# Start-up reordered: parameter transposes in two batches, first weight and modulation loads re-paced across queues, matmul streams grouped per output bank

A Trainium2 kernel in raw Bass, reviewed for correctness before it was run.

## The reference

~~~python
import jax, jax.numpy as jnp
from jax import lax
import numpy as np
D_MODEL = 1024
BATCH = 1
SEQ = 512
DEPTH = 2
CTX_LEN = 256
GRID_W = 64
N_MIXERS = 2
N_CONV_LAYERS = (DEPTH + 1) // 2
N_RET_LAYERS = DEPTH // 2
CONV_WIDTH = 31
RET_HEADS = 4
RET_DK = D_MODEL // RET_HEADS
RET_DV = D_MODEL // RET_HEADS
RET_QK = RET_HEADS * RET_DK
RET_V = RET_HEADS * RET_DV
RET_IN = 2 * RET_QK + 3 * RET_V
RET_CHUNK = 128
FFN_DIM = ((8 * D_MODEL // 3 + 127) // 128) * 128
FFN_CONV_WIDTH = 3
ROPE_BASE = 10000.0
NORM_EPS = 1e-6
GN_EPS = 1e-5
kernel_name = "hybrid_conformer_retention_dit"
def rmsnorm(x, g):
    x32 = x.astype(jnp.float32)
    y = x32 * lax.rsqrt(jnp.mean(x32 * x32, axis=-1, keepdims=True) + NORM_EPS)
    return (y * g.astype(jnp.float32)).astype(x.dtype)
def layernorm(x, g, b):
    x32 = x.astype(jnp.float32)
    mu = jnp.mean(x32, axis=-1, keepdims=True)
    var = jnp.mean(jnp.square(x32 - mu), axis=-1, keepdims=True)
    y = (x32 - mu) * lax.rsqrt(var + NORM_EPS) * g.astype(jnp.float32) + b.astype(jnp.float32)
    return y.astype(x.dtype)
def modulate(h, shift, scale):
    return h * (1 + scale) + shift
def dwconv(x, w, b):
    k = w.shape[0]
    y = lax.conv_general_dilated(x, w[:, None, :], window_strides=(1,), padding=[(k // 2, k // 2)],
                                 dimension_numbers=("NWC", "WIO", "NWC"),
                                 feature_group_count=x.shape[-1])
    return y + b
def conv_module(h, pw1_w, pw1_b, dw_w, dw_b, ln_g, ln_b, pw2_w, pw2_b):
    z = h @ pw1_w + pw1_b
    a, g = jnp.split(z, 2, axis=-1)
    u = a * jax.nn.sigmoid(g)
    u = dwconv(u, dw_w, dw_b)
    u = jax.nn.silu(layernorm(u, ln_g, ln_b))
    return u @ pw2_w + pw2_b
def conv_ffn(h, w_in, dw_w, dw_b, w_out):
    z = h @ w_in
    u, g = z[..., :FFN_DIM], z[..., FFN_DIM:]
    g = dwconv(g, dw_w, dw_b)
    return (u * jax.nn.silu(g)) @ w_out
def rope_1d(t, pos):
    half = t.shape[-1] // 2
    freqs = ROPE_BASE ** (-jnp.arange(half, dtype=jnp.float32) / half)
    ang = pos[:, None] * freqs[None, :]
    cos = jnp.cos(ang)[None, :, None, :]
    sin = jnp.sin(ang)[None, :, None, :]
    t1, t2 = t[..., :half], t[..., half:]
    return jnp.concatenate([t1 * cos - t2 * sin, t1 * sin + t2 * cos], axis=-1)
def rope_2d(t, row_pos, col_pos):
    half = t.shape[-1] // 2
    t32 = t.astype(jnp.float32)
    out = jnp.concatenate([rope_1d(t32[..., :half], row_pos), rope_1d(t32[..., half:], col_pos)], axis=-1)
    return out.astype(t.dtype)
def chunk_retention(q, k, v, log_gamma, s0):
    b, l, h, _ = q.shape
    n_chunks = l // RET_CHUNK
    def to_chunks(t):
        return t.astype(jnp.float32).reshape(b, n_chunks, RET_CHUNK, h, -1).transpose(1, 0, 3, 2, 4)
    idx = jnp.arange(RET_CHUNK, dtype=jnp.float32)
    diff = idx[:, None] - idx[None, :]
    dmask = jnp.where(diff[None] >= 0, jnp.exp(jnp.maximum(diff, 0.0)[None] * log_gamma[:, None, None]), 0.0)
    xi = jnp.exp((idx + 1.0)[None, :] * log_gamma[:, None])[:, :, None]
    zeta = jnp.exp((RET_CHUNK - 1.0 - idx)[None, :] * log_gamma[:, None])[:, :, None]
    g_chunk = jnp.exp(RET_CHUNK * log_gamma)[:, None, None]
    def step(s, qkv):
        qc, kc, vc = qkv
        scores = jnp.einsum("bhid,bhjd->bhij", qc, kc) * dmask
        o = jnp.einsum("bhij,bhjv->bhiv", scores, vc) + jnp.einsum("bhid,bhdv->bhiv", qc, s) * xi
        s = g_chunk * s + jnp.einsum("bhjd,bhjv->bhdv", kc * zeta, vc)
        return s, o
    s_final, o = lax.scan(step, s0, (to_chunks(q), to_chunks(k), to_chunks(v)))
    o = o.transpose(1, 0, 3, 2, 4).reshape(b, l, h, -1)
    return o, s_final
def retention_project(h, w_in):
    b, l, _ = h.shape
    z = h @ w_in
    q = z[..., :RET_QK].reshape(b, l, RET_HEADS, RET_DK)
    k = z[..., RET_QK:2 * RET_QK].reshape(b, l, RET_HEADS, RET_DK) * (RET_DK ** -0.5)
    v = z[..., 2 * RET_QK:2 * RET_QK + RET_V].reshape(b, l, RET_HEADS, RET_DV)
    g_f = z[..., 2 * RET_QK + RET_V:2 * RET_QK + 2 * RET_V]
    g_b = z[..., 2 * RET_QK + 2 * RET_V:]
    return q, k, v, g_f, g_b
def head_groupnorm(o, g):
    b, l, _, _ = o.shape
    mu = jnp.mean(o, axis=-1, keepdims=True)
    var = jnp.mean(jnp.square(o - mu), axis=-1, keepdims=True)
    y = (o - mu) * lax.rsqrt(var + GN_EPS)
    return y.reshape(b, l, RET_V) * g.astype(jnp.float32)
def retention_output(o_f, o_b, g_f, g_b, gn_f, gn_b, w_out):
    y = (jax.nn.silu(g_f.astype(jnp.float32)) * head_groupnorm(o_f, gn_f)
         + jax.nn.silu(g_b.astype(jnp.float32)) * head_groupnorm(o_b, gn_b))
    return y.astype(w_out.dtype) @ w_out
def retention_mixer(h, hc, w_in, w_out, a_f, a_b, gn_f, gn_b, row_pos, col_pos, with_ctx_out):
    lg_f = -jnp.exp(a_f.astype(jnp.float32))
    lg_b = -jnp.exp(a_b.astype(jnp.float32))
    qc, kc, vc, gcf, gcb = retention_project(hc, w_in)
    s0 = jnp.zeros((hc.shape[0], RET_HEADS, RET_DK, RET_DV), jnp.float32)
    oc_f, sc_f = chunk_retention(qc, kc, vc, lg_f, s0)
    oc_b, sc_b = chunk_retention(qc[:, ::-1], kc[:, ::-1], vc[:, ::-1], lg_b, s0)
    q, k, v, gf, gb = retention_project(h, w_in)
    q = rope_2d(q, row_pos, col_pos)
    k = rope_2d(k, row_pos, col_pos)
    o_f, _ = chunk_retention(q, k, v, lg_f, sc_f)
    o_b, _ = chunk_retention(q[:, ::-1], k[:, ::-1], v[:, ::-1], lg_b, sc_b)
    y = retention_output(o_f, o_b[:, ::-1], gf, gb, gn_f, gn_b, w_out)
    yc = retention_output(oc_f, oc_b[:, ::-1], gcf, gcb, gn_f, gn_b, w_out) if with_ctx_out else None
    return y, yc
def setup_inputs(seed: int = 0) -> dict:
    key = jax.random.key(seed)
    ks = jax.random.split(key, 32)
    f32 = jnp.float32
    d, f = D_MODEL, FFN_DIM
    na, nb = N_CONV_LAYERS, N_RET_LAYERS
    def nrm(k, shape, scale):
        return jax.random.normal(k, shape, f32) * scale
    base_decay = jnp.asarray(np.log(-np.log(1.0 - 2.0 ** (-5.0 - np.arange(RET_HEADS)))), dtype=f32)
    return {
        "x": nrm(ks[0], (BATCH, SEQ, d), 1.0),
        "c": nrm(ks[1], (BATCH, d), 1.0),
        "ctx": nrm(ks[2], (BATCH, CTX_LEN, d), 1.0),
        "c_ctx": nrm(ks[3], (d,), 1.0),
        "ada_w": nrm(ks[4], (DEPTH, d, 6 * d), 0.5 * d ** -0.5),
        "ada_b": nrm(ks[5], (DEPTH, 6 * d), 0.01),
        "norm1_g": 1.0 + nrm(ks[6], (DEPTH, d), 0.02),
        "norm2_g": 1.0 + nrm(ks[7], (DEPTH, d), 0.02),
        "conv_pw1_w": nrm(ks[8], (na, d, 2 * d), d ** -0.5),
        "conv_pw1_b": nrm(ks[9], (na, 2 * d), 0.01),
        "conv_dw_w": nrm(ks[10], (na, CONV_WIDTH, d), CONV_WIDTH ** -0.5),
        "conv_dw_b": nrm(ks[11], (na, d), 0.01),
        "conv_ln_g": 1.0 + nrm(ks[12], (na, d), 0.02),
        "conv_ln_b": nrm(ks[13], (na, d), 0.01),
        "conv_pw2_w": nrm(ks[14], (na, d, d), d ** -0.5),
        "conv_pw2_b": nrm(ks[15], (na, d), 0.01),
        "ret_w_in": nrm(ks[16], (nb, d, RET_IN), d ** -0.5),
        "ret_w_out": nrm(ks[17], (nb, RET_V, d), RET_V ** -0.5),
        "ret_decay_f": base_decay[None, :] + nrm(ks[18], (nb, RET_HEADS), 0.01),
        "ret_decay_b": base_decay[None, :] + nrm(ks[19], (nb, RET_HEADS), 0.01),
        "ret_gn_f": 1.0 + nrm(ks[20], (nb, RET_V), 0.02),
        "ret_gn_b": 1.0 + nrm(ks[21], (nb, RET_V), 0.02),
        "ffn_w_in": nrm(ks[22], (DEPTH, d, 2 * f), d ** -0.5),
        "ffn_dw_w": nrm(ks[23], (DEPTH, FFN_CONV_WIDTH, f), FFN_CONV_WIDTH ** -0.5),
        "ffn_dw_b": nrm(ks[24], (DEPTH, f), 0.01),
        "ffn_w_out": nrm(ks[25], (DEPTH, f, d), f ** -0.5),
        "final_g": 1.0 + nrm(ks[26], (d,), 0.02),
    }
def reference(x, c, ctx, c_ctx, ada_w, ada_b, norm1_g, norm2_g,
              conv_pw1_w, conv_pw1_b, conv_dw_w, conv_dw_b, conv_ln_g, conv_ln_b, conv_pw2_w, conv_pw2_b,
              ret_w_in, ret_w_out, ret_decay_f, ret_decay_b, ret_gn_f, ret_gn_b,
              ffn_w_in, ffn_dw_w, ffn_dw_b, ffn_w_out, final_g):
    seq_len = x.shape[1]
    rows = seq_len // GRID_W
    row_pos = jnp.repeat(jnp.arange(rows, dtype=jnp.float32), GRID_W)
    col_pos = jnp.tile(jnp.arange(GRID_W, dtype=jnp.float32), rows)
    silu_c = jax.nn.silu(c)
    silu_cc = jax.nn.silu(c_ctx)
    hctx = ctx
    for i in range(DEPTH):
        last = i == DEPTH - 1
        j = i // N_MIXERS
        mod_x = (silu_c @ ada_w[i] + ada_b[i])[:, None, :]
        mod_c = (silu_cc @ ada_w[i] + ada_b[i])[None, None, :]
        sx1, cx1, gx1, sx2, cx2, gx2 = jnp.split(mod_x, 6, axis=-1)
        sc1, cc1, gc1, sc2, cc2, gc2 = jnp.split(mod_c, 6, axis=-1)
        hx = modulate(rmsnorm(x, norm1_g[i]), sx1, cx1)
        hc = modulate(rmsnorm(hctx, norm1_g[i]), sc1, cc1)
        if i % N_MIXERS == 0:
            conv_args = (conv_pw1_w[j], conv_pw1_b[j], conv_dw_w[j], conv_dw_b[j],
                         conv_ln_g[j], conv_ln_b[j], conv_pw2_w[j], conv_pw2_b[j])
            yx = conv_module(hx, *conv_args)
            yc = None if last else conv_module(hc, *conv_args)
        else:
            yx, yc = retention_mixer(hx, hc, ret_w_in[j], ret_w_out[j], ret_decay_f[j], ret_decay_b[j],
                                     ret_gn_f[j], ret_gn_b[j], row_pos, col_pos, not last)
        x = x + gx1 * yx
        hx = modulate(rmsnorm(x, norm2_g[i]), sx2, cx2)
        x = x + gx2 * conv_ffn(hx, ffn_w_in[i], ffn_dw_w[i], ffn_dw_b[i], ffn_w_out[i])
        if not last:
            hctx = hctx + gc1 * yc
            hc = modulate(rmsnorm(hctx, norm2_g[i]), sc2, cc2)
            hctx = hctx + gc2 * conv_ffn(hc, ffn_w_in[i], ffn_dw_w[i], ffn_dw_b[i], ffn_w_out[i])
    return rmsnorm(x, final_g)
_drawn_inputs = setup_inputs
def setup_inputs(seed=0):
    import zlib
    import numpy as np
    out = dict(_drawn_inputs(seed))
    spreads = {}
    factors = {'ada_b': 2.978,
     'norm1_g': 5.068,
     'norm2_g': 6.264,
     'conv_pw1_b': 8.0,
     'conv_dw_b': 8.0,
     'conv_ln_g': 8.0,
     'conv_ln_b': 8.0,
     'conv_pw2_b': 8.0,
     'ret_gn_f': 8.0,
     'ret_gn_b': 8.0,
     'ffn_dw_b': 8.0,
     'final_g': 2.792}
    for name, (base, spread) in spreads.items():
        noise = np.random.default_rng([zlib.crc32(name.encode()), seed]).standard_normal(out[name].shape)
        drawn = base * np.exp(spread * noise) if base else spread * noise
        out[name] = __import__('jax').numpy.asarray(drawn.astype(out[name].dtype))
    for name, factor in factors.items():
        out[name] = (out[name] * factor).astype(out[name].dtype)
    return out
~~~

## The kernel before

This version passed the check below.

Parts that the change does not touch are left out, as marked.

~~~python
from contextlib import ExitStack
import concourse.bass as bass
from concourse import mybir
F32 = mybir.dt.float32
F32R = mybir.dt.float32r
ALU = mybir.AluOpType
ACT = mybir.ActivationFunctionType
ds = bass.ds
P = 128
D = 1024
KT = D // P
LAT, CTX = 512, 256
TOK = LAT + CTX
LT, CT = LAT // P, CTX // P
PART = CTX
DEPTH = 2
F = ((8 * D // 3 + 127) // 128) * 128
FT = F // P
TAPS = 31
PAD = TAPS // 2
CTX_PAD = PAD + LAT + PAD
PADW = CTX_PAD + CTX + PAD
CTX_OUT = LAT + PAD
OUTW = CTX_OUT + CTX
HEADS, DH = 4, 256
GRID_W = 64
ROWS = LAT // GRID_W
NORM_EPS, GN_EPS = 1e-6, 1e-5
CHUNKS = [FT - 16, 8, 8]
RING = 4
PW1, PW2 = 0, KT
FFN0 = PW2 + KT // 2
FFN_BLOCKS = FT + 4 * len(CHUNKS)
RET = FFN0 + FFN_BLOCKS
RET_OUT = RET + 5 * HEADS
FFN1 = RET_OUT + KT // 2
BLOCKS = FFN1 + FFN_BLOCKS
UNITS = 2 * BLOCKS
NORM_PARTS = [0, 3, 3, 3, 2, 2]
PARTS_BEFORE = [sum(NORM_PARTS[:n]) for n in range(7)]
FULL = KT // 2
OUT_BANK = [0, 1, 2, 3]
def tail_uses(parts):
    return FULL + (KT - FULL) * parts
S_XT = 0
S_PW1 = S_XT + 12
S_LN = S_PW1 + 2 * KT
S_PW2 = S_LN + 2
S_FFN0 = S_PW2 + 3 * KT
S_FFN = FT + KT * (len(CHUNKS) - 1)
S_RET = S_FFN0 + S_FFN + tail_uses(3)
HEAD_USES = 8
S_RET_OUT = S_RET + HEAD_USES * HEADS
S_FFN1 = S_RET_OUT + tail_uses(2)
S_OUT = S_FFN1 + S_FFN + tail_uses(2)
X_FFN0 = 3 * KT
X_RET_OUT = X_FFN0 + 2 * KT + tail_uses(3)
X_FFN1 = X_RET_OUT + tail_uses(2)
SQ_BEFORE = {2: 0, 3: 3 * KT, 4: 3 * KT + tail_uses(3), 5: 3 * KT + tail_uses(3) + tail_uses(2)}
ADDS_BEFORE = {2: 0, 3: 3 * (KT - 1), 4: 3 * (KT - 1) + tail_uses(3) - 1, 5: 3 * (KT - 1) + tail_uses(3) + tail_uses(2) - 2}
PARTS_DONE = {2: 0, 3: 2 * KT, 4: 2 * KT + 8, 5: 2 * KT + 12}
TAIL_TILES = [[], [0, 1, 2], [3, 4, 5], [6, 7]]
LN_TILES = [[0, 1], [2, 3], [4, 5], [6, 7]]
# ... lines 64 to 74 left out
ADA_B = 0
NORM1, NORM2 = 96, 112
PW1_B, DW_B, LN_G, LN_B, PW2_B, FFN_DW_B, FINAL_G, C_COL = 128, 144, 152, 160, 168, 176, 220, 228
DW_W = 256
FFN_DW_W = 512
GROUP = 4
FIRST_GROUPS = [0, 2, 1, 3]
DVE_TAPS = 19
ACT_TAPS = TAPS - DVE_TAPS
PROD_RING = 4
def backbone(nc, x, c, ctx_tok, c_ctx, ada_w, ada_b, norm1_g, norm2_g, pw1_w, pw1_b, dw_w, dw_b, ln_g, ln_b,
             pw2_w, pw2_b, ret_w_in, ret_w_out, decay_f, decay_b, gn_f, gn_b, ffn_w_in, ffn_dw_w, ffn_dw_b,
             ffn_w_out, final_g, eye, ages, tri_low, tri_up, rope_row, rope_col, token_cols, out):
    with ExitStack() as stack:
        def sb(name, shape, dt=F32, where=stack):
            return where.enter_context(nc.sbuf_tensor(name, shape, dt))
        def sem(name):
            return stack.enter_context(nc.semaphore(name))
        X = sb("X", [P, KT, TOK])
# ... lines 94 to 133 left out
        with ExitStack() as ph:
# ... lines 135 to 138 left out
            V = sb("V", [P, LT, DH], F32, ph)
# ... lines 140 to 150 left out
        def ada_row(m):
            if isinstance(m, int) and m < 4:
                return rstd[:, 0:GROUP * P]
            beside = not isinstance(m, int) or m <= 20
            return flat_tmp[:, 2 * TOK - GROUP * P:] if beside else ada_row0[:]
        ada_tail = w_raw[:, 2:4, :].rearrange("p s n -> p (s n)").rearrange("p (k n) -> p k n", n=GROUP * P)
# ... lines 157 to 167 left out
        xin = conv[:, :, :].rearrange("p a b -> p (a b)")[:, 0:6 * D].rearrange("p (t d) -> p t d", t=6)
        prow = tmp[:, :, :].rearrange("p a b -> p (a b)")[:, 0:768].rearrange("p (a b) -> p a b", b=P)
        otok = conv[:, :, :].rearrange("p a b -> p (a b)")[:, 0:LT * D].rearrange("p (t d) -> p t d", t=LT)
        ps = stack.enter_context(nc.psum_tensor("ps", [P, 8, 512], F32))
        rstd_rows = ps[:, 4:6, :].rearrange("p a b -> p (a b)")[:, 0:TOK]
        tap_acc = ps[:, 3:5, :].rearrange("p a b -> p (a b)")[:, 0:OUTW]
        raw_ready = [sem(f"raw_ready{r}") for r in range(RING)]
        hi_ready = sem("hi_ready")
        lo_ready = sem("lo_ready")
        unit_done = sem("unit_done")
        slot_read = [sem("slot_read0"), sem("slot_read1")]
        par_rows = sem("par_rows")
        consts_in = sem("consts_in")
        eye_in = sem("eye_in")
        ages_in = sem("ages_in")
        tokens_in = [sem("tokens_in0"), sem("tokens_in1"), sem("tokens_in2")]
        ada_first_in = [sem(f"ada_first_in{g}") for g in range(4)]
        part_done = sem("part_done")
        stat_sq = sem("stat_sq")
        stat_used = sem("stat_used")
        filled = sem("filled")
        par_T = sem("par_T")
        par_ready = sem("par_ready")
        silu_c_ready = sem("silu_c_ready")
        ada_in = [sem("ada_in0"), sem("ada_in1")]
        ada_done = sem("ada_done")
        ada_row_ready = sem("ada_row_ready")
        ada_T = sem("ada_T")
# ... lines 196 to 254 left out
        LATS, CTXS = slice(0, LAT), slice(LAT, TOK)
        FIRST_CTX = [ps[:, 2, 0:CTX], ps[:, 6, 0:CTX]]
# ... lines 257 to 260 left out
        def stat_bank(norm, t):
            bank = (1, 4, 5)[t] if norm < 2 else 6 + (PARTS_BEFORE[norm] + t) % 2
            return ps[:, bank, 0:PART]
        def modulation_of(norm, t):
            return (0 if norm < 3 else 1), (0 if norm in (0, 3) else 1), t // 2
# ... lines 266 to 276 left out
        block = stack.enter_context(nc.Block())
        def load_first(eng, m, half):
            rows = slice(half * D // 2, (half + 1) * D // 2)
            g = FIRST_GROUPS[m]
            eng.dma_start(ada_first[m][half], ada_w[0][rows, g * GROUP * P:(g + 1) * GROUP * P]
                          .rearrange("(k p) n -> p k n", p=P)).then_inc(ada_first_in[m], 16)
        @block.sync
        def _(sp):
            for n, (lo, rows, src) in enumerate([
                    (0, 96, ada_b.rearrange("l (t p) -> (l t) p", p=P)),
                    (NORM1, 16, norm1_g.rearrange("l (t p) -> (l t) p", p=P)),
                    (NORM2, 16, norm2_g.rearrange("l (t p) -> (l t) p", p=P)),
                    (PW1_B, 16, pw1_b.rearrange("l (t p) -> (l t) p", p=P)),
                    (DW_B, 8, dw_b.rearrange("l (t p) -> (l t) p", p=P)),
                    (LN_G, 8, ln_g.rearrange("l (t p) -> (l t) p", p=P)),
                    (LN_B, 8, ln_b.rearrange("l (t p) -> (l t) p", p=P)),
                    (PW2_B, 8, pw2_b.rearrange("l (t p) -> (l t) p", p=P)),
                    (FFN_DW_B, 44, ffn_dw_b.rearrange("l (t p) -> (l t) p", p=P)),
                    (FINAL_G, 8, final_g.rearrange("(t p) -> t p", p=P)),
                    (C_COL, 8, c.rearrange("b (t p) -> (b t) p", p=P)),
                    (C_COL + 8, 8, c_ctx.rearrange("(t p) -> t p", p=P)),
                    (DW_W, 128, dw_w[0].rearrange("k (t p) -> (k t) p", p=P)[0:128]),
                    (DW_W + 128, 120, dw_w[0].rearrange("k (t p) -> (k t) p", p=P)[128:248]),
                    (FFN_DW_W, 66, ffn_dw_w[0].rearrange("k (t p) -> (k t) p", p=P)),
                    (FFN_DW_W + 128, 66, ffn_dw_w[1].rearrange("k (t p) -> (k t) p", p=P))]):
                r0 = lo % P
                sp.dma_start(prow[r0:r0 + rows, lo // P, :], src).then_inc(par_rows, 16)
                if n == 0:
                    sp.dma_start(ident[:], eye).then_inc(eye_in, 16)
            for dst, src in ((rrow[:], rope_row), (rcol[:], rope_col), (tcol[:], token_cols),
                             (decay_log[:, 0:HEADS], decay_f.to_broadcast([P, HEADS])),
                             (decay_log[:, HEADS:], decay_b.to_broadcast([P, HEADS]))):
                sp.dma_start(dst, src).then_inc(consts_in, 16)
            def load(unit, r, src):
                if not (isinstance(unit, int) and unit < RING):
                    sp.wait_ge(lo_ready, unit - (RING - 1))
                k = src.shape[0] // P
                sp.dma_start(w_raw[:, r, 0:k * P].rearrange("p (k n) -> p k n", n=P),
                             src.rearrange("(k p) n -> p k n", p=P)).then_inc(raw_ready[r], 16)
            def load_pairs(first, w, half, n):
                def body(i):
                    for q in range(2):
                        for h in range(2):
                            load(2 * first + 4 * i + 2 * q + h, 2 * q + h,
                                 w[:, ds(i * (2 * P) + (q * P + h * half), P)])
                with sp.Fori(0, n // 2) as i:
                    body(i)
            def load_cols(first, w, n):
                with sp.Fori(0, n // 2) as i:
                    for u in range(4):
                        load(2 * first + 4 * i + u, u, w[:, ds(i * (4 * P) + u * P, P)])
# ... lines 328 to 340 left out
                    col = (unit - 2 * KT) * P
                    load(unit, unit % RING, pw2_w[0][:, col:col + P])
            def load_group(m):
                layer, g = (m % 2, m // 2 - 2 + (4 if m % 2 == 0 else 0)) if m < 20 else (1, m - 12)
                for half in range(2):
                    sp.wait_ge(ada_done, 2 * m - 1 + half)
                    rows = slice(half * D // 2, (half + 1) * D // 2)
                    sp.dma_start(ada[:, half], ada_w[layer][rows, g * GROUP * P:(g + 1) * GROUP * P]
                                 .rearrange("(k p) n -> p k n", p=P)).then_inc(ada_in[half], 16)
            for t in range(2):
                sp.wait_ge(tokens_in[t], 32)
            load_conv(0)
            load_conv(1)
            for half in range(2):
                sp.wait_ge(ada_done, 1 + half)
                load_first(sp, 3, half)
            sp.wait_ge(ada_done, 6)
            load_conv(2)
            load_conv(3)
            load_group(4)
            for b in range(KT + 2):
                load_conv(2 * b + 4)
                load_conv(2 * b + 5)
                for m in (2 * b + 5, 2 * b + 6):
                    if m < 24:
# ... lines 366 to 374 left out
            for t in range(2):
                for jj in range(KT // 2):
                    n = 4 * t + jj
                    sp.wait_ge(slot_read[n % 2], (S_OUT + n) // 2 + 1)
                    cols = slice(2 * jj * P, 2 * (jj + 1) * P)
                    sp.dma_start(out[0].rearrange("(t p) d -> p t d", p=P)[:, 2 * t:2 * t + 2, cols],
                                 otok[:, 2 * t:2 * t + 2, cols]).then_inc(stored, 16)
            sp.wait_ge(stored, 16 * KT)
        @block.gpsimd
        def _(pool):
            nc.gpsimd.memset(mean_of[:], 1.0 / D).then_inc(filled, 1)
            nc.gpsimd.memset(eps[:, 0:1], NORM_EPS).then_inc(filled, 1)
            nc.gpsimd.memset(eps[:, 1:2], GN_EPS).then_inc(filled, 1)
            nc.gpsimd.memset(silu_c[:], 0.0).then_inc(filled, 1)
            pool.wait_ge(tokens_in[0], 32)
            for m in range(3):
                for half in range(2):
                    load_first(pool, m, half)
            for b in range(KT):
                row = conv[:, b, 0:OUTW]
                for n in range(1, ACT_TAPS):
                    at = (ACT_TAPS - 1) * b + n - 1
                    pool.wait_ge(prod_ready, ACT_TAPS * b + n + 1)
                    if at:
                        pool.wait_ge(prod_added, at)
                    nc.gpsimd.tensor_tensor(row, row, prod[:, at % PROD_RING, 0:OUTW], ALU.add).then_inc(prod_added, 1)
                pool.wait_ge(prod_added, (ACT_TAPS - 1) * (b + 1))
                pool.wait_ge(slot_read[1], S_PW1 // 2 + b + 1)
                nc.gpsimd.tensor_tensor(row, row, tap_row[:, b % 2, 0:OUTW], ALU.add).then_inc(conv_ready, 1)
            for h in range(HEADS):
                if h == 0:
                    pool.wait_ge(h_lo_ready, KT * PARTS_BEFORE[4])
                    for dst, src in ((iota, ages), (tlow, tri_low), (tup, tri_up)):
                        pool.dma_start(dst[:], src).then_inc(ages_in, 16)
                else:
                    pool.wait_ge(y_step, 3 * h)
                for n, g in enumerate((gn_f, gn_b)):
                    pool.dma_start(gn_row[:, n, :], g[:, h * DH:(h + 1) * DH].to_broadcast([P, DH])) \
                        .then_inc(gn_in, 16)
        @block.tensor
        def _(pe):
            def mm(o, a, b, first, last):
                return nc.tensor.matmul(o, a, b, start=first, stop=last, skip_group_check=True)
            def slot_free(s, half):
                p = s % 2
                if half is None:
                    half = s // 2
                if not (isinstance(half, int) and half < 1):
                    pe.wait_ge(slot_read[p], half)
            def unit_product(unit, r, kt, src, streams, ready=None, done=unit_done, k0=0, k1=None):
                s_hi, s_lo = src
                pe.wait_ge(lo_ready, unit + 1)
                for k in range(k0, kt if k1 is None else k1):
                    if ready is not None:
                        pe.wait_ge(ready[0], ready[1] + (k + 1))
                    a_hi, a_lo = w_hi[:, r, k * P:(k + 1) * P], w_lo[:, r, k * P:(k + 1) * P]
                    for a, b in ((a_hi, s_hi), (a_hi, s_lo), (a_lo, s_hi)):
                        for o, toks in streams:
                            m = mm(o, a, b[:, k, toks], k == 0 and a is a_hi and b is s_hi, k == kt - 1 and a is a_lo)
                if done is not None:
                    m.then_inc(done, 1)
                return m
            def slot(p, bank):
                return ps[:, 3 * p + bank, :]
            def pair_block(blk, q, s, half, src, both, ready):
                slot_free(s, half)
                for h in range(2):
                    streams = [(slot(s % 2, h), LATS)]
                    if both:
                        streams.append((slot(s % 2, 2)[:, h * CTX:(h + 1) * CTX], CTXS))
                    unit_product(2 * blk + h, 2 * q + h, KT, src, streams, ready)
            def sum_squares(norm, t):
                g = PARTS_BEFORE[norm] + t
# ... lines 448 to 450 left out
            def sum_tiles(norm, t, n_at, steps, src):
                for n in range(steps):
                    pe.wait_ge(stat_sq, n_at + n + 1)
                    tiles = src(n)
                    for a, tile in enumerate(tiles):
                        last = n == steps - 1 and a == len(tiles) - 1
                        m = mm(stat_bank(norm, t), mean_of[:], tile, n == 0 and a == 0, last)
                    m.then_inc(sq_summed if n == steps - 1 else stat_used, 1)
            def first_two(blk, s, kt, src, both, ready):
                streams = [[(ps[:, u, :], LATS)] + ([(FIRST_CTX[u], CTXS)] if both else []) for u in range(2)]
                slot_free(s, None)
                for u in range(2):
                    unit_product(2 * blk + u, u, kt, src, streams[u], ready, None, 0, kt - 1)
                for u in range(2):
                    unit_product(2 * blk + u, u, kt, src, streams[u], ready, unit_done, kt - 1)
            def out_phase(blk, s, kt, src, both, ready):
                first_two(blk, s, kt, src, both, ready)
                for i in range(2):
                    for u in range(4):
# ... lines 470 to 475 left out
            def part_slot_free(s, n):
                if n < 2:
                    slot_free(s + n, None)
                elif n >= 6:
                    pe.wait_ge(slot_read[(s + n) % 2], (s + n) // 2 - 2)
            def by_parts(unit, s, kt, src, parts, norm):
                for t in range(parts):
                    for i in range(4):
# ... lines 484 to 489 left out
            def retention_out(blk, s, norm):
# ... lines 491 to 503 left out
                by_parts(2 * blk + FULL, s + FULL, KT, src, 2, norm)
            def out_phase_norm(blk, s, kt, src, both, ready, norm):
                first_two(blk, s, kt, src, both, ready)
                for u in range(2, FULL):
# ... lines 508 to 512 left out
            def ada_products(m):
                if not isinstance(m, int) or m:
                    pe.wait_ge(ada_row_ready, m)
                first = isinstance(m, int) and m < 4
                for half in range(2):
                    if first:
                        pe.wait_ge(ada_first_in[m], 32)
                    else:
                        pe.wait_ge(ada_in[half], 16 * m - 48)
                    w = ada_first[m][half] if first else ada[:, half]
                    for k in range(KT // 2):
                        o = mm(ps[32 * k:32 * k + 32, 6, :], silu_c[:, half * (KT // 2) + k, :], w[:, k, :],
                               half == 0, half == 1)
                    o.then_inc(ada_done, 1)
            def ada_transposes(m):
                pe.wait_ge(ada_row_ready, m + 1)
                if not isinstance(m, int) or m:
                    pe.wait_ge(mod_sum, m)
                for t in range(GROUP):
                    o = nc.tensor.transpose(ps[:, 7, t * P:(t + 1) * P], ada_row(m)[:, t * P:(t + 1) * P], ident[:])
                o.then_inc(ada_T, 1)
            def token_transposes(t):
                pe.wait_ge(tokens_in[t], 32)
                for jj in range(KT // 2):
                    s = S_XT + 4 * t + jj
                    slot_free(s, None)
                    for a in range(2):
                        for tt in range(2):
                            m = nc.tensor.transpose(slot(s % 2, 0)[:, a * PART + tt * P:a * PART + (tt + 1) * P],
                                                    xin[:, 2 * t + tt, (2 * jj + a) * P:(2 * jj + a + 1) * P], ident[:])
                    m.then_inc(xT_done, 1)
            pe.wait_ge(eye_in, 16)
            token_transposes(0)
            token_transposes(1)
            pe.wait_ge(par_rows, 16 * 16)
            for j, rows in enumerate((128, 116, 128, 120, 66, 66)):
                m = nc.tensor.transpose(ps[:, 6 + j // 4, (j % 4) * P:(j % 4) * P + rows], prow[0:rows, j, :],
                                        ident[0:rows, 0:rows])
            m.then_inc(par_T, 1)
            token_transposes(2)
            pe.wait_ge(filled, 4)
            pe.wait_ge(diag_ready, 1)
            mm(ps[:, 4, :], mean_of[:], flat_sq[:, LATS], True, True)
            mm(ps[:, 5, 0:CTX], mean_of[:], flat_sq[:, CTXS], True, True).then_inc(rows_ready, 1)
            pe.wait_ge(silu_c_ready, 2)
            pe.wait_ge(par_ready, 1)
            ada_products(0)
            ada_transposes(0)
            ada_products(1)
            ada_transposes(1)
            def first_block(h, k0, k1):
                streams = [(slot(0, h), LATS), (ps[:, 2 + h, 0:CTX], CTXS)]
                unit_product(h, h, KT, (H_hi, H_lo), streams, (h0_lo_ready, 0), unit_done if k1 == KT else None, k0, k1)
            for p in range(2):
                pe.wait_ge(slot_read[p], S_PW1 // 2)
            first_block(0, 0, 2)
            ada_products(2)
            first_block(0, 2, 4)
            ada_transposes(2)
            ada_products(3)
            first_block(1, 0, 1)
            ada_transposes(3)
            first_block(1, 1, 4)
            first_block(0, KT // 2, KT)
            ada_products(4)
            first_block(1, KT // 2, KT)
            ada_transposes(4)
            ada_products(5)
            def pw1_body(i):
                for q in range(2):
                    b = 2 * i + q
                    pe.wait_ge(slot_read[0], b + S_PW1 // 2)
# ... lines 585 to 626 left out
            def ffn(blk, s, layer, both):
                norm = 2 + 2 * layer
                last = 2 if both else 1
                H = (H_hi, H_lo)
# ... lines 631 to 654 left out
            H2 = (H_hi, H_lo)
            def token_major(blk, streams):
                u0 = 2 * blk % RING
                pe.wait_ge(lo_ready, 2 * blk + 2)
# ... lines 659 to 755 left out
        def _(act):
            A = nc.scalar.activation
            def split_hi(unit, r):
                if isinstance(unit, int):
                    if unit >= UNITS:
                        return
                    act.wait_ge(raw_ready[r], 16 * (unit // RING + 1))
                    if unit >= RING:
                        act.wait_ge(unit_done, unit - (RING - 1))
                A(w_hi[:, r, :], w_raw[:, r, :], ACT.Copy).then_inc(hi_ready, 1)
            def split_hi_at(base, i, off):
                unit = base + off
# ... lines 768 to 770 left out
                act.wait_ge(unit_done, 4 * i + (unit - (RING - 1)))
                A(w_hi[:, unit % RING, :], w_raw[:, unit % RING, :], ACT.Copy).then_inc(hi_ready, 1)
            def bank(p, b):
                return ps[:, 3 * p + b, :]
            def square(norm, u, w, t=None):
# ... lines 776 to 785 left out
            def norm_hi(norm, t, tiles):
                n_at = KT * (PARTS_BEFORE[norm] + t)
                def hi(j):
# ... lines 789 to 792 left out
                    else:
                        A(H_hi[:, j, part(t)], b, ACT.Identity, bias=shift(norm, t, j)).then_inc(h_hi_ready, 1)
                for n, j in enumerate(tiles):
                    act.wait_ge(scaled, n_at + j + 1)
                    if norm != 1:
                        hi(j)
                        continue
                    b = norm_buf[j % 4][:, part(t)]
                    A(b, b, ACT.Silu, scale=par[:, LN_G + j:LN_G + j + 1], bias=par[:, LN_B + j:LN_B + j + 1]) \
                        .then_inc(modulated, 1)
                    if n:
                        hi(tiles[n - 1])
                if norm == 1 and tiles:
                    hi(tiles[-1])
            def ada_copy(m):
                act.wait_ge(ada_done, 2 * m + 2)
                if not isinstance(m, int) or m:
                    act.wait_ge(ada_T, m)
                A(ada_row(m), ps[:, 6, :], ACT.Copy).then_inc(ada_row_ready, 1)
            for t in range(LT):
                act.dma_start(xin[:, t, :], x[0, t * P:(t + 1) * P, :]).then_inc(tokens_in[t // 2], 16)
            for t in range(CT):
                act.dma_start(xin[:, LT + t, :], ctx_tok[0, t * P:(t + 1) * P, :]).then_inc(tokens_in[2], 16)
            act.wait_ge(filled, 4)
            for s in range(S_PW1):
                t, jj = s // 4, s % 4
                if s == 8:
                    act.wait_ge(par_ready, 1)
                    for v in range(2):
                        A(silu_c[:, :, v], par[:, C_COL + 8 * v:C_COL + 8 * v + 8], ACT.Silu).then_inc(silu_c_ready, 1)
                act.wait_ge(xT_done, s + 1)
                A(X[:, 2 * jj:2 * jj + 2, part(t)], bank(s % 2, 0).rearrange("p (a n) -> p a n", a=2), ACT.Copy) \
                    .then_inc(slot_read[s % 2], 1)
            act.wait_ge(tok_var, 2)
            A(tok_rstd[:], tok_mv[:, :, 1], ACT.Sqrt, bias=eps[:, 0:1]).then_inc(tok_std, 1)
            split_hi(0, 0)
            split_hi(1, 1)
            ada_copy(0)
            ada_copy(1)
            def first_hi(j):
                act.wait_ge(mod_ready, 2 if j < KT // 2 else 4)
                act.wait_ge(xn_ready, j + 1)
                for m, toks in groups(True):
                    a = A(H_hi[:, j, toks], xn(j, toks), ACT.Identity, scale=gain[:, 0, 0, j, m:m + 1],
                          bias=mod[:, 0, j, m:m + 1])
                a.then_inc(h0_hi_ready, 1)
            for j in range(KT // 2):
                first_hi(j)
                if j == 1:
                    ada_copy(2)
            ada_copy(3)
            split_hi(2, 2)
            for j in range(KT // 2, KT):
                first_hi(j)
            act.wait_ge(h0_lo_ready, KT)
            def products(b, ns):
                act.wait_ge(slot_read[0], S_PW1 // 2 + b + 1)
                for n in ns:
                    k = DVE_TAPS + n
# ... lines 852 to 854 left out
                    else:
                        dst = prod[:, at % PROD_RING, 0:OUTW]
                        if at >= PROD_RING:
                            act.wait_ge(prod_added, at - PROD_RING + 1)
                    w = par[:, DW_W + KT * k + b:DW_W + KT * k + b + 1]
                    A(dst, upad[b % 2][:, k:k + OUTW], ACT.Copy, scale=w).then_inc(prod_ready, 1)
            for b in range(KT):
                split_hi(2 * b + 3, (2 * b + 3) % RING)
                ada_copy(2 * b + 4)
                split_hi(2 * b + 4, (2 * b + 4) % RING)
                act.wait_ge(unit_done, 2 * b + 2)
                bias = par[:, PW1_B + KT + b:PW1_B + KT + b + 1]
                A(rstd[:, LATS], bank(0, 1), ACT.Sigmoid, bias=bias)
                A(rstd[:, CTXS], bank(0, 2)[:, CTX:] if b else ps[:, 3, 0:CTX], ACT.Sigmoid, bias=bias).then_inc(sig_ready, 1)
                ada_copy(2 * b + 5)
                products(b, range(ACT_TAPS))
            ada_copy(20)
            split_hi(2 * PW2 + 3, 3)
            ada_copy(21)
            def center_squares(t):
                for j in range(KT):
# ... lines 876 to 898 left out
            def gated_part(p, b, t, gates, bias=None):
                A(tmp[:, p, part(t)], bank(p, b)[:, 0:PART], ACT.Identity, scale=gates[t // 2],
                  bias=0.0 if bias is None else bias[t // 2]).then_inc(slot_read[p], 1)
            def out_phase(blk, s, x_at, both, layer, gate_at):
                for i in range(2):
# ... lines 904 to 1057 left out
            for n in range(8):
# ... lines 1059 to 1063 left out
                A(otok[:, 2 * t:2 * t + 2, 2 * jj * P:2 * (jj + 1) * P],
                  bank(p, 0).rearrange("p (t n) -> p t n", t=2), ACT.Copy).then_inc(slot_read[p], 1)
        @block.vector
        def _(dve):
            v = nc.vector
            def bank(p, b):
                return ps[:, 3 * p + b, :]
            def split_lo(unit, r):
                if isinstance(unit, int) and unit >= UNITS:
                    return
# ... lines 1074 to 1115 left out
            def two(ap):
                return ap.unsqueeze(2).to_broadcast([P, ap.shape[1], 2])
            def ada_sum(m, layer, g):
                dve.wait_ge(ada_T, m + 1)
                v.tensor_reduce(mod[:, layer, GROUP * g:GROUP * (g + 1), :],
                                ps[:, 7, :].rearrange("p (t j c) -> p t c j", j=4, c=32)[:, :, 0:2, :],
                                mybir.AxisListType.X, ALU.add).then_inc(mod_sum, 1)
            def modulation(m, layer, t0, t1, at):
# ... lines 1124 to 1129 left out
                for sub, (col, g) in enumerate(((8, NORM1), (32, NORM2))):
                    if t0 <= col < t1:
                        v.scalar_tensor_tensor(gain[:, layer, sub], mod[:, layer, col:col + KT, :], 1.0,
                                               two(par[:, g + KT * layer:g + KT * (layer + 1)]), ALU.add, ALU.mult) \
                            .then_inc(mod_ready, 1)
            def first_modulation(m, half):
                dve.wait_ge(mod_sum, m)
                js = slice(half * GROUP, (half + 1) * GROUP)
                rows = par[:, ADA_B:ADA_B + 2 * KT].rearrange("p (a j) -> p a j", a=2)[:, :, js]
                cols = mod[:, 0, 0:2 * KT, :].rearrange("p (a j) c -> p a j c", a=2)[:, :, js, :]
                v.tensor_tensor(cols, cols, rows.unsqueeze(3).to_broadcast([P, 2, GROUP, 2]), ALU.add).then_inc(mod_ready, 1)
                dve.wait_ge(mod_ready, 2 * half + 1)
                v.scalar_tensor_tensor(gain[:, 0, 0, js, :], mod[:, 0, KT + half * GROUP:KT + (half + 1) * GROUP, :], 1.0,
                                       two(par[:, NORM1 + half * GROUP:NORM1 + (half + 1) * GROUP]), ALU.add, ALU.mult) \
                    .then_inc(mod_ready, 1)
                dve.wait_ge(mod_ready, 2 * half + 2)
            def first_shifted(j):
                if j >= 4:
                    dve.wait_ge(h0_lo_ready, j - 3)
                for m, toks in groups(True):
                    o = v.tensor_scalar(norm_buf[j % 4][:, toks], xn(j, toks), gain[:, 0, 0, j, m:m + 1],
                                        mod[:, 0, j, m:m + 1], ALU.mult, ALU.add)
                o.then_inc(h0_shifted, 1)
# ... lines 1153 to 1157 left out
            def first_tiles(js):
                first_shifted(js[0])
                for a, j in enumerate(js):
                    if a + 1 < len(js):
                        first_shifted(js[a + 1])
                    first_lo(j)
            for t in range(6):
                if t % 2 == 0:
                    dve.wait_ge(tokens_in[t // 2], 32)
                for half in range(2):
                    o = v.bn_stats(tok_st[:, t, half, :], xin[:, t, half * 512:(half + 1) * 512])
            o.then_inc(tok_stats, 1)
            dve.wait_ge(tok_stats, 1)
            for t in range(6):
                o = v.bn_aggr(tok_mv[:, t, :], tok_st[:, t, :, :])
            o.then_inc(tok_stats, 1)
            dve.wait_ge(tok_stats, 2)
            v.tensor_tensor(tok_rstd[:], tok_mv[:, :, 0], tok_mv[:, :, 0], ALU.mult).then_inc(tok_var, 1)
            dve.wait_ge(tok_var, 1)
            v.tensor_tensor(tok_mv[:, :, 1], tok_mv[:, :, 1], tok_rstd[:], ALU.add).then_inc(tok_var, 1)
            dve.wait_ge(par_T, 1)
            v.tensor_copy(par[:, 0:244], ps[:, 6, 0:244])
            v.tensor_copy(par[:, 256:504], ps[:, 6, 256:504])
            for layer in range(DEPTH):
                o = v.tensor_copy(par[:, FFN_DW_W + P * layer:FFN_DW_W + P * layer + 66],
                                  ps[:, 7, P * layer:P * layer + 66])
            o.then_inc(par_ready, 1)
            dve.wait_ge(tok_std, 1)
            v.reciprocal(tok_rstd[:], tok_rstd[:]).then_inc(tok_rstd_ready, 1)
            dve.wait_ge(tok_rstd_ready, 1)
            dve.wait_ge(eye_in, 16)
            for t in range(6):
                o = v.tensor_scalar(flat_sq[:, t * P:(t + 1) * P], ident[:], tok_rstd[:, t:t + 1], float(D),
                                    ALU.mult, ALU.mult)
            o.then_inc(diag_ready, 1)
            split_lo(0, 0)
            split_lo(1, 1)
            for p in range(2):
                dve.wait_ge(slot_read[p], S_PW1 // 2)
            dve.wait_ge(par_ready, 1)
            dve.wait_ge(rows_ready, 1)
            for j in range(KT):
                v.tensor_tensor(xn(j), X[:, j, :], rstd_rows, ALU.mult).then_inc(xn_ready, 1)
                if j == 3:
                    ada_sum(0, 0, FIRST_GROUPS[0])
            dve.wait_ge(xn_ready, KT)
            ada_sum(1, 0, FIRST_GROUPS[1])
            first_modulation(2, 0)
            first_tiles(range(KT // 2))
            ada_sum(2, 0, FIRST_GROUPS[2])
            split_lo(2, 2)
            ada_sum(3, 0, FIRST_GROUPS[3])
            first_modulation(4, 1)
            first_tiles(range(KT // 2, KT))
            dve.wait_ge(h0_lo_ready, KT)
            for b in upad:
                for lo, hi in ((0, PAD), (PAD + LAT, CTX_PAD), (CTX_PAD + CTX, PADW)):
                    o = v.memset(b[:, lo:hi], 0.0)
            o.then_inc(padded, 1)
            def taps(b, ks):
                for k in ks:
                    n = b * (DVE_TAPS - 1) + k
                    w = par[:, DW_W + KT * k + b:DW_W + KT * k + b + 1]
                    if n:
                        dve.wait_ge(tap_done, n)
                    if k == 0:
                        o = v.tensor_scalar(tap_acc, upad[b % 2][:, 0:OUTW], w, par[:, DW_B + b:DW_B + b + 1],
                                            ALU.mult, ALU.add)
                    elif k < DVE_TAPS - 1:
# ... lines 1227 to 1235 left out
            for b in range(KT):
                split_lo(2 * b + 3, (2 * b + 3) % RING)
                split_lo(2 * b + 4, (2 * b + 4) % RING)
                dve.wait_ge(sig_ready, b + 1)
                if b == 0:
# ... lines 1241 to 1542 left out
_INS = ["x", "c", "ctx", "c_ctx", "ada_w", "ada_b", "norm1_g", "norm2_g", "conv_pw1_w", "conv_pw1_b", "conv_dw_w",
# ... lines 1544 to 1565 left out
def kernel(**inputs):
# ... lines 1567 to 1572 left out
    for name, a in [(n, _np.ascontiguousarray(inputs[n])) for n in _INS] + list(shape_constants().items()):
        arrays[f"in_{name}"] = a
        args.append(nc.dram_tensor(f"in_{name}", a.shape, _mybir.dt.from_np(a.dtype), kind="ExternalInput").ap())
    args.append(nc.dram_tensor("out", (1, LAT, D), _mybir.dt.float32, kind="ExternalOutput").ap())
# ... lines 1577 to 1580 left out
~~~

## The change

The change shortens the kernel's start. The rows needed for the conditioning vector and norms arrive and are transposed first, and the convolution tap rows follow later through PSUM bank 1 under their own semaphore. The fourth first-layer modulation group moves from the sync queue to the gpsimd queue, and the first pw1 weight loads are paced against the modulation loads instead of the token loads. Splits, modulation copies and first matmul blocks are reordered to match, and `unit_product` finishes one output stream before it starts the next.

~~~diff
--- before.py
+++ after.py
@@ -176,8 +176,9 @@
         lo_ready = sem("lo_ready")
         unit_done = sem("unit_done")
         slot_read = [sem("slot_read0"), sem("slot_read1")]
         par_rows = sem("par_rows")
+        tap_rows = sem("tap_rows")
         consts_in = sem("consts_in")
         eye_in = sem("eye_in")
         ages_in = sem("ages_in")
         tokens_in = [sem("tokens_in0"), sem("tokens_in1"), sem("tokens_in2")]
@@ -282,8 +283,10 @@
                           .rearrange("(k p) n -> p k n", p=P)).then_inc(ada_first_in[m], 16)
         @block.sync
         def _(sp):
             for n, (lo, rows, src) in enumerate([
+                    (C_COL, 8, c.rearrange("b (t p) -> (b t) p", p=P)),
+                    (C_COL + 8, 8, c_ctx.rearrange("(t p) -> t p", p=P)),
                     (0, 96, ada_b.rearrange("l (t p) -> (l t) p", p=P)),
                     (NORM1, 16, norm1_g.rearrange("l (t p) -> (l t) p", p=P)),
                     (NORM2, 16, norm2_g.rearrange("l (t p) -> (l t) p", p=P)),
                     (PW1_B, 16, pw1_b.rearrange("l (t p) -> (l t) p", p=P)),
@@ -292,16 +295,14 @@
                     (LN_B, 8, ln_b.rearrange("l (t p) -> (l t) p", p=P)),
                     (PW2_B, 8, pw2_b.rearrange("l (t p) -> (l t) p", p=P)),
                     (FFN_DW_B, 44, ffn_dw_b.rearrange("l (t p) -> (l t) p", p=P)),
                     (FINAL_G, 8, final_g.rearrange("(t p) -> t p", p=P)),
-                    (C_COL, 8, c.rearrange("b (t p) -> (b t) p", p=P)),
-                    (C_COL + 8, 8, c_ctx.rearrange("(t p) -> t p", p=P)),
                     (DW_W, 128, dw_w[0].rearrange("k (t p) -> (k t) p", p=P)[0:128]),
                     (DW_W + 128, 120, dw_w[0].rearrange("k (t p) -> (k t) p", p=P)[128:248]),
                     (FFN_DW_W, 66, ffn_dw_w[0].rearrange("k (t p) -> (k t) p", p=P)),
                     (FFN_DW_W + 128, 66, ffn_dw_w[1].rearrange("k (t p) -> (k t) p", p=P))]):
                 r0 = lo % P
-                sp.dma_start(prow[r0:r0 + rows, lo // P, :], src).then_inc(par_rows, 16)
+                sp.dma_start(prow[r0:r0 + rows, lo // P, :], src).then_inc(par_rows if lo < DW_W else tap_rows, 16)
                 if n == 0:
                     sp.dma_start(ident[:], eye).then_inc(eye_in, 16)
             for dst, src in ((rrow[:], rope_row), (rcol[:], rope_col), (tcol[:], token_cols),
                              (decay_log[:, 0:HEADS], decay_f.to_broadcast([P, HEADS])),
@@ -346,15 +347,11 @@
                     sp.wait_ge(ada_done, 2 * m - 1 + half)
                     rows = slice(half * D // 2, (half + 1) * D // 2)
                     sp.dma_start(ada[:, half], ada_w[layer][rows, g * GROUP * P:(g + 1) * GROUP * P]
                                  .rearrange("(k p) n -> p k n", p=P)).then_inc(ada_in[half], 16)
-            for t in range(2):
-                sp.wait_ge(tokens_in[t], 32)
+            sp.wait_ge(ada_first_in[1], 16)
             load_conv(0)
             load_conv(1)
-            for half in range(2):
-                sp.wait_ge(ada_done, 1 + half)
-                load_first(sp, 3, half)
             sp.wait_ge(ada_done, 6)
             load_conv(2)
             load_conv(3)
             load_group(4)
@@ -386,11 +383,16 @@
             nc.gpsimd.memset(eps[:, 0:1], NORM_EPS).then_inc(filled, 1)
             nc.gpsimd.memset(eps[:, 1:2], GN_EPS).then_inc(filled, 1)
             nc.gpsimd.memset(silu_c[:], 0.0).then_inc(filled, 1)
             pool.wait_ge(tokens_in[0], 32)
-            for m in range(3):
+            for m in range(2):
                 for half in range(2):
                     load_first(pool, m, half)
+            for half in range(2):
+                load_first(pool, 2, half)
+            for half in range(2):
+                pool.wait_ge(ada_done, 1 + half)
+                load_first(pool, 3, half)
             for b in range(KT):
                 row = conv[:, b, 0:OUTW]
                 for n in range(1, ACT_TAPS):
                     at = (ACT_TAPS - 1) * b + n - 1
@@ -423,14 +425,14 @@
                     pe.wait_ge(slot_read[p], half)
             def unit_product(unit, r, kt, src, streams, ready=None, done=unit_done, k0=0, k1=None):
                 s_hi, s_lo = src
                 pe.wait_ge(lo_ready, unit + 1)
-                for k in range(k0, kt if k1 is None else k1):
-                    if ready is not None:
-                        pe.wait_ge(ready[0], ready[1] + (k + 1))
-                    a_hi, a_lo = w_hi[:, r, k * P:(k + 1) * P], w_lo[:, r, k * P:(k + 1) * P]
-                    for a, b in ((a_hi, s_hi), (a_hi, s_lo), (a_lo, s_hi)):
-                        for o, toks in streams:
+                for n, (o, toks) in enumerate(streams):
+                    for k in range(k0, kt if k1 is None else k1):
+                        if ready is not None and n == 0:
+                            pe.wait_ge(ready[0], ready[1] + (k + 1))
+                        a_hi, a_lo = w_hi[:, r, k * P:(k + 1) * P], w_lo[:, r, k * P:(k + 1) * P]
+                        for a, b in ((a_hi, s_hi), (a_hi, s_lo), (a_lo, s_hi)):
                             m = mm(o, a, b[:, k, toks], k == 0 and a is a_hi and b is s_hi, k == kt - 1 and a is a_lo)
                 if done is not None:
                     m.then_inc(done, 1)
                 return m
@@ -543,21 +545,24 @@
                     m.then_inc(xT_done, 1)
             pe.wait_ge(eye_in, 16)
             token_transposes(0)
             token_transposes(1)
-            pe.wait_ge(par_rows, 16 * 16)
-            for j, rows in enumerate((128, 116, 128, 120, 66, 66)):
-                m = nc.tensor.transpose(ps[:, 6 + j // 4, (j % 4) * P:(j % 4) * P + rows], prow[0:rows, j, :],
-                                        ident[0:rows, 0:rows])
-            m.then_inc(par_T, 1)
+            def par_transposes(blocks, bank):
+                for n, (j, rows) in enumerate(blocks):
+                    m = nc.tensor.transpose(ps[:, bank, n * P:n * P + rows], prow[0:rows, j, :], ident[0:rows, 0:rows])
+                m.then_inc(par_T, 1)
+            pe.wait_ge(par_rows, 16 * 12)
+            par_transposes([(0, 128), (1, 116)], 6)
             token_transposes(2)
             pe.wait_ge(filled, 4)
             pe.wait_ge(diag_ready, 1)
             mm(ps[:, 4, :], mean_of[:], flat_sq[:, LATS], True, True)
             mm(ps[:, 5, 0:CTX], mean_of[:], flat_sq[:, CTXS], True, True).then_inc(rows_ready, 1)
             pe.wait_ge(silu_c_ready, 2)
             pe.wait_ge(par_ready, 1)
             ada_products(0)
+            pe.wait_ge(tap_rows, 16 * 4)
+            par_transposes([(2, 128), (3, 120), (4, 66), (5, 66)], 1)
             ada_transposes(0)
             ada_products(1)
             ada_transposes(1)
             def first_block(h, k0, k1):
@@ -568,12 +573,14 @@
             first_block(0, 0, 2)
             ada_products(2)
             first_block(0, 2, 4)
             ada_transposes(2)
+            pe.wait_ge(par_ready, 2)
+            first_block(1, 0, 1)
             ada_products(3)
-            first_block(1, 0, 1)
+            first_block(1, 1, 2)
             ada_transposes(3)
-            first_block(1, 1, 4)
+            first_block(1, 2, 4)
             first_block(0, KT // 2, KT)
             ada_products(4)
             first_block(1, KT // 2, KT)
             ada_transposes(4)
@@ -824,12 +831,11 @@
                 A(X[:, 2 * jj:2 * jj + 2, part(t)], bank(s % 2, 0).rearrange("p (a n) -> p a n", a=2), ACT.Copy) \
                     .then_inc(slot_read[s % 2], 1)
             act.wait_ge(tok_var, 2)
             A(tok_rstd[:], tok_mv[:, :, 1], ACT.Sqrt, bias=eps[:, 0:1]).then_inc(tok_std, 1)
-            split_hi(0, 0)
-            split_hi(1, 1)
             ada_copy(0)
             ada_copy(1)
+            split_hi(0, 0)
             def first_hi(j):
                 act.wait_ge(mod_ready, 2 if j < KT // 2 else 4)
                 act.wait_ge(xn_ready, j + 1)
                 for m, toks in groups(True):
@@ -837,10 +843,10 @@
                           bias=mod[:, 0, j, m:m + 1])
                 a.then_inc(h0_hi_ready, 1)
             for j in range(KT // 2):
                 first_hi(j)
-                if j == 1:
-                    ada_copy(2)
+            split_hi(1, 1)
+            ada_copy(2)
             ada_copy(3)
             split_hi(2, 2)
             for j in range(KT // 2, KT):
                 first_hi(j)
@@ -1163,8 +1169,11 @@
                     first_lo(j)
             for t in range(6):
                 if t % 2 == 0:
                     dve.wait_ge(tokens_in[t // 2], 32)
+                if t == 4:
+                    dve.wait_ge(par_T, 1)
+                    v.tensor_copy(par[:, 0:244], ps[:, 6, 0:244]).then_inc(par_ready, 1)
                 for half in range(2):
                     o = v.bn_stats(tok_st[:, t, half, :], xin[:, t, half * 512:(half + 1) * 512])
             o.then_inc(tok_stats, 1)
             dve.wait_ge(tok_stats, 1)
@@ -1174,37 +1183,36 @@
             dve.wait_ge(tok_stats, 2)
             v.tensor_tensor(tok_rstd[:], tok_mv[:, :, 0], tok_mv[:, :, 0], ALU.mult).then_inc(tok_var, 1)
             dve.wait_ge(tok_var, 1)
             v.tensor_tensor(tok_mv[:, :, 1], tok_mv[:, :, 1], tok_rstd[:], ALU.add).then_inc(tok_var, 1)
-            dve.wait_ge(par_T, 1)
-            v.tensor_copy(par[:, 0:244], ps[:, 6, 0:244])
-            v.tensor_copy(par[:, 256:504], ps[:, 6, 256:504])
-            for layer in range(DEPTH):
-                o = v.tensor_copy(par[:, FFN_DW_W + P * layer:FFN_DW_W + P * layer + 66],
-                                  ps[:, 7, P * layer:P * layer + 66])
-            o.then_inc(par_ready, 1)
             dve.wait_ge(tok_std, 1)
             v.reciprocal(tok_rstd[:], tok_rstd[:]).then_inc(tok_rstd_ready, 1)
             dve.wait_ge(tok_rstd_ready, 1)
             dve.wait_ge(eye_in, 16)
             for t in range(6):
                 o = v.tensor_scalar(flat_sq[:, t * P:(t + 1) * P], ident[:], tok_rstd[:, t:t + 1], float(D),
                                     ALU.mult, ALU.mult)
             o.then_inc(diag_ready, 1)
-            split_lo(0, 0)
-            split_lo(1, 1)
             for p in range(2):
                 dve.wait_ge(slot_read[p], S_PW1 // 2)
-            dve.wait_ge(par_ready, 1)
             dve.wait_ge(rows_ready, 1)
             for j in range(KT):
                 v.tensor_tensor(xn(j), X[:, j, :], rstd_rows, ALU.mult).then_inc(xn_ready, 1)
-                if j == 3:
-                    ada_sum(0, 0, FIRST_GROUPS[0])
+                if j == 5:
+                    dve.wait_ge(par_T, 2)
+                    v.tensor_copy(par[:, 256:504], ps[:, 1, 0:248])
+                    for layer in range(DEPTH):
+                        o = v.tensor_copy(par[:, FFN_DW_W + P * layer:FFN_DW_W + P * layer + 66],
+                                          ps[:, 1, 256 + P * layer:256 + P * layer + 66])
+                    o.then_inc(par_ready, 1)
             dve.wait_ge(xn_ready, KT)
+            dve.wait_ge(par_ready, 2)
+            ada_sum(0, 0, FIRST_GROUPS[0])
             ada_sum(1, 0, FIRST_GROUPS[1])
             first_modulation(2, 0)
+            split_lo(0, 0)
             first_tiles(range(KT // 2))
+            split_lo(1, 1)
             ada_sum(2, 0, FIRST_GROUPS[2])
             split_lo(2, 2)
             ada_sum(3, 0, FIRST_GROUPS[3])
             first_modulation(4, 1)
~~~

## The check

The check is the build for the chip, then a run in the instruction-level simulator with its race detector on. The run must end, and the outputs must be finite and agree with the reference within bounds. The ways it can end:

A. it passes
B. a data race: two accesses to the same memory (SBUF, PSUM or DRAM) that nothing orders, a PSUM bank conflict among them
C. a semaphore race: a wait that different increments can meet, or an increment or clear that is not ordered with a wait and can change what the wait sees
D. deadlock or hang: instructions wait on each other for ever, whether the build finds the cycle, the simulator stops, or the run times out
E. NaN or inf turns up in an output or on the way
F. wrong values: finite, but they differ from the reference by more than the check allows
G. a read of memory that was never written or still holds another tile's data, or an access out of bounds
H. the build refuses the kernel: no space, an operand or instruction that the hardware rules do not allow, or a check of the builder such as low-precision accumulation
I. the chip stops the program with an error

## The review, before the run

**DMA semaphores.** The list now has 12 entries with `lo < DW_W` and 4 at or above it. `pe.wait_ge(par_rows, 16 * 12)` and `pe.wait_ge(tap_rows, 16 * 4)` are therefore both full counts. `tokens_in[t]` is waited at 32 for two DMAs. `ada_first_in[m]` is waited at 32 by PE for its two halves.

The new line `sp.wait_ge(ada_first_in[1], 16)` differs. `load_first(pool, 1, 0)` and `load_first(pool, 1, 1)` are issued back to back on gpsimd. Each adds 16 to this one semaphore, and nothing is waited on between them. The value 16 can come from half 0, from half 1, or from a mixture of engine completions of both.

The Trainium skill's DMA page says that DMAs on one queue do not complete in order, and that two in flight on one semaphore make an intermediate count meaningless. No data hangs on this wait. It only paces `load_conv(0)` and `load_conv(1)` into `w_raw` slots 0 and 1, so no value goes wrong. A detector that judges the wait itself still sees a threshold that either increment can meet. The other visible DMA waits either take the full count or have one transfer in flight per semaphore. This line deserves the least trust.

**Bank 6.** The first batch writes columns 0:244. DVE copies them and raises `par_ready` to 1. PE waits for 1 before `ada_products(0)` reuses the bank. Safe.

**Bank 1.** The second batch fills 0:248, 256:322 and 384:450, and the DVE copies use the same offsets. The next writer is `first_block(1, 0, 1)` through `slot(0, 1)`, behind `pe.wait_ge(par_ready, 2)`. `first_block(0, …)` uses banks 0 and 2 only. Token transposes use 0 and 3, the norm rows 4 and 5, and modulation 6 and 7. Safe.

**prow.** It occupies `tmp` columns 0:768 and is now read later. For groups 4 to 20, `ada_row` uses columns 1024:1536. DVE's `norm_buf` writes follow `dve.wait_ge(par_T, 2)`. The `xn` writes for j=0..5 and the `flat_sq` diagonal precede that wait. `xn` is too large for `tmp`, and `flat_sq` appears by name to be another buffer, though its definition is hidden.

**par.** ACT reads the conditioning columns after `par_ready` 1. Its tap weights are read after `act.wait_ge(h0_lo_ready, KT)`, which DVE raises after the tap copies. DVE waits on `par_ready` 2 itself before `first_modulation` and the taps.

**Deadlock.**
- ACT at s=8 waits for `par_ready` 1, which needs `par_T` 1 and `tokens_in[2]`. PE reaches `par_T` 1 after transposes whose slot reads ACT has already passed.
- DVE at j=5 waits for `par_T` 2. That needs `ada_products(0)` and the tap rows, neither of which waits for later DVE work.
- `first_block(0, 0, 2)` needs `lo_ready` 1, and `split_lo(0, 0)` now precedes `first_tiles`.
- `first_block(1, 0, 1)` needs `lo_ready` 2. ACT's `split_hi(1, 1)` comes after four `first_hi` calls, which need only `mod_ready` 2 and `xn_ready`.
- `split_lo(2, 2)` waits on ACT after `ada_copy(3)`, so on `ada_done` 8. PE reaches 8 using `lo_ready` 2, `ada_row_ready` 3 and `ada_first_in[3]`.

No cycle appears.

**Group 3 load.** Pool waits on `ada_done` 1 and then 2 before reloading, the same guard SP had. `load_conv(2)` still waits for `ada_done` 6.

**unit_product.** Each stream keeps one start at k=0 and one stop at k=kt-1. The `ready` waits are all taken on stream 0, before any later stream reads the same k. The increment stays on the last matmul, and matmuls complete in order. Finishing one stream first cannot clear another stream's open accumulation bits. Products and their order per output are unchanged, so the numerics hold.

**Reads and bounds.** The 128 and 116 rows of the first two `prow` columns are fully covered by the 12 loads. The tap blocks of 128, 120, 66 and 66 rows are covered too.

Chances: A 35%, B 7%, C 50%, D 3%, E 1%, F 2%, G 1%, H 1%, I 0%.

Forecast: C.

## The result

The version failed with a semaphore race.

~~~text
SemaphoreRace: SP (I-75) waits for semaphore $118 ada_first_in1 >= 16, which can be met by Pool (I-859) (incremented it to 16) and also by Pool (I-860) (incremented it to 32): on hardware the wait may pass after either.
~~~

## The repair

A later version passed the same check. Against the failing version:

~~~diff
--- before.py
+++ after.py
@@ -342,19 +342,19 @@
                     col = (unit - 2 * KT) * P
                     load(unit, unit % RING, pw2_w[0][:, col:col + P])
             def load_group(m):
                 layer, g = (m % 2, m // 2 - 2 + (4 if m % 2 == 0 else 0)) if m < 20 else (1, m - 12)
                 for half in range(2):
                     sp.wait_ge(ada_done, 2 * m - 1 + half)
                     rows = slice(half * D // 2, (half + 1) * D // 2)
                     sp.dma_start(ada[:, half], ada_w[layer][rows, g * GROUP * P:(g + 1) * GROUP * P]
                                  .rearrange("(k p) n -> p k n", p=P)).then_inc(ada_in[half], 16)
-            sp.wait_ge(ada_first_in[1], 16)
+            sp.wait_ge(ada_first_in[0], 32)
             load_conv(0)
             load_conv(1)
             sp.wait_ge(ada_done, 6)
             load_conv(2)
             load_conv(3)
             load_group(4)
             for b in range(KT + 2):
                 load_conv(2 * b + 4)
                 load_conv(2 * b + 5)
~~~

## Why

**The fault.** A new wait and two loads meet on one semaphore. On the sync queue the new pacing line is `sp.wait_ge(ada_first_in[1], 16)`. On the gpsimd queue the loads come from `for m in range(2):`, `for half in range(2):`, `load_first(pool, m, half)`. Each call ends in `.then_inc(ada_first_in[m], 16)`.

The trips of that loop, in order, are (0,0), (0,1), (1,0) and (1,1). Only the last two touch `ada_first_in[1]`, so it climbs 0, 16, 32. The semaphore is created as `sem(f"ada_first_in{g}")`, which gives the name `ada_first_in1` in the message. Its two visible increments are those two trips, and the message lists two Pool instructions, I-859 (to 16) and I-860 (to 32). In code order, I-859 is half 0 and I-860 is half 1.

Pool waits for nothing between the two calls, so both transfers can be in flight together. In the simulator's order half 0 brings the count to 16, but nothing forces that order. Half 1 could finish first and bring it to 16 itself. SP's wait then passes after a different transfer. That is the message: the wait "can be met by Pool (I-859)" and "also by Pool (I-860)". The Trainium skill's page "DMA: Bandwidth & Descriptors" gives the same rule: transfers issued on one queue may complete out of order. With two in flight on one semaphore, a partial count can be a mixture of both.

PE's wait on this semaphore, `pe.wait_ge(ada_first_in[m], 32)`, takes the full count and is sound. The partial wait on SP is the one the tool names.

**The repair.** It changes one line, to `sp.wait_ge(ada_first_in[0], 32)`. Group 0 also has two loads, trips (0,0) and (0,1), so 32 is everything that semaphore receives in the lines shown. Neither transfer alone can supply 32, so the wait means one thing: both halves have landed.

This cures the ambiguity instead of hiding it, because SP is still held back by a real event. The pacing point moves: at this line SP no longer waits for any part of group 1, but for all of group 0.

**What the wait protected.** The repaired version never waits on group 1 before `load_conv(0)` and `load_conv(1)`, and it passed the check with the race detector on. So nothing that the check sees depended on group 1 having landed before those two loads. The old wait could only pace the loads. The kernel before the change waited there for tokens and not for group 0, in the lines shown, and it passed, so the wait on group 0 probably only paces as well. The definition of `ada_first` and part of `load_conv` are among the lines left out.

**Lines with nothing to do with it.** The following stand unchanged in the version that passed:
- the split into `par_rows` and `tap_rows`;
- the second transpose batch in bank 1;
- the new loop order in `unit_product`;
- the moved `split_hi`, `split_lo` and `ada_copy` calls;
- the group 3 load on Pool.

Waiting for `ada_first_in[1]` at 32, or giving each half its own semaphore, should also remove the ambiguity (not run). The first would hold the pw1 loads back until both halves of group 1 had landed.

## On a chip

On a chip the wait could pass when either half, or parts of both, had landed, by the completion rules in the Trainium skill's "DMA: Bandwidth & Descriptors". That would most likely shift only when the first pw1 loads start, since the repaired version drops SP's wait on group 1 before those loads and still passes the race detector and the value check. No chip run is shown, so this rests on that page, the code and the simulator's result.

## The review in hindsight

The forecast was right, and the deciding step was to count increments per semaphore instead of asking only whether data was at risk: "Each adds 16 to this one semaphore, and nothing is waited on between them." It then separated two questions. For data it found that the wait "only paces `load_conv(0)` and `load_conv(1)`", which the repaired run supports for group 1. For the semaphore it said that a detector which judges the wait itself "still sees a threshold that either increment can meet", which is almost the wording of the message.

It left A at 35%, perhaps because harmless pacing might have been let through. The check judges the wait, not the damage. The other suspicions it closed (bank 1, `prow`, the deadlock chains, the stream order in `unit_product`) agree with the repaired version, which passed with all of those lines unchanged.

## What to carry to other kernels

When a new wait is placed on an existing DMA semaphore, list every transfer that increments it and ask whether more than one can be in flight at that moment. If so, a count that some of them can reach without the others does not say which have landed, and a partial count such as 16 of 32 can fail the race check even where the wait only paces other work. To wait for one transfer among several, give it its own semaphore. Waiting for the full count of an earlier group, as this repair did, says nothing about whether the later group has landed, so it can replace a wait that paces but not one that guards the later group's data.
